# A change to a kernel

A Trainium2 kernel in Tile for eight cores. Each change is traced through the code before it is run; then its result is given, and at the end why.

## The inputs

From the reference program:

~~~python
D_MODEL = 1024
BATCH = 1
SEQ = 512
DEPTH = 2
GRID_W = 64
NA_HEADS = 8
NA_HEAD_DIM = 64
NA_WIN_ROWS = 8
NA_WIN_COLS = 16
NA_W = NA_HEADS * NA_HEAD_DIM
RET_HEADS = 4
RET_QK_DIM = 128
RET_V_DIM = 256
RET_CHUNK = 128
RET_QK_W = RET_HEADS * RET_QK_DIM
RET_V_W = RET_HEADS * RET_V_DIM
ROPE_BASE = 10000.0
IN_SIZES = (NA_W, NA_W, NA_W, RET_QK_W, RET_QK_W, RET_V_W, RET_V_W, D_MODEL, D_MODEL)
IN_SPLITS = tuple(int(s) for s in np.cumsum(IN_SIZES)[:-1])
D_IN = int(sum(IN_SIZES))
D_FF = 2816
CONV_W = 3
PLE_DIM = 256
LN_EPS = 1e-5
GN_EPS = 1e-6
DEEPNORM_ALPHA = (2.0 * DEPTH) ** 0.25
DEEPNORM_BETA = (8.0 * DEPTH) ** -0.25
kernel_name = "hybrid_na2d_retention_deepnorm_encoder"
_drawn_inputs = setup_float32
def setup_float32(seed: int = 0) -> dict:
    key = jax.random.key(0)
    ks = jax.random.split(key, 20)
    f32 = jnp.float32
    nrm = lambda k, shape: jax.random.normal(k, shape, f32)
    beta = DEEPNORM_BETA
    col_scale = np.ones((D_IN,), np.float32)
    col_scale[2 * NA_W:3 * NA_W] = beta
    v0 = 3 * NA_W + 2 * RET_QK_W
    col_scale[v0:v0 + RET_V_W] = beta
    gam = 1.0 - 2.0 ** (-5.0 - np.arange(RET_HEADS))
    base_logit = jnp.asarray(np.log(gam / (1.0 - gam)), f32)
    return {
        "x": nrm(ks[0], (BATCH, SEQ, D_MODEL)),
        "p": nrm(ks[1], (DEPTH, BATCH, SEQ, PLE_DIM)),
        "w_in": nrm(ks[2], (DEPTH, D_MODEL, D_IN)) * (D_MODEL ** -0.5) * jnp.asarray(col_scale),
        "na_rpb": 0.02 * nrm(ks[3], (DEPTH, NA_HEADS, 2 * NA_WIN_ROWS - 1, 2 * NA_WIN_COLS - 1)),
        "ret_decay_f": base_logit + 0.01 * nrm(ks[4], (DEPTH, RET_HEADS)),
        "ret_decay_b": base_logit + 0.01 * nrm(ks[5], (DEPTH, RET_HEADS)),
        "w_branch_a": nrm(ks[6], (DEPTH, NA_W, D_MODEL)) * (NA_W ** -0.5) * beta,
        "w_branch_b": nrm(ks[7], (DEPTH, RET_V_W, D_MODEL)) * (RET_V_W ** -0.5) * beta,
        "w_out": nrm(ks[8], (DEPTH, D_MODEL, D_MODEL)) * (D_MODEL ** -0.5) * beta,
        "ln1_g": 1.0 + 0.02 * nrm(ks[9], (DEPTH, D_MODEL)),
        "ln1_b": 0.02 * nrm(ks[10], (DEPTH, D_MODEL)),
        "w_up": nrm(ks[11], (DEPTH, D_MODEL, 2 * D_FF)) * (D_MODEL ** -0.5) * beta,
        "conv_w": nrm(ks[12], (DEPTH, CONV_W, 2 * D_FF)) * (CONV_W ** -0.5),
        "conv_b": 0.02 * nrm(ks[13], (DEPTH, 2 * D_FF)),
        "w_down": nrm(ks[14], (DEPTH, D_FF, D_MODEL)) * (D_FF ** -0.5) * beta,
        "w_ple_gate": nrm(ks[15], (DEPTH, D_MODEL, D_MODEL)) * (D_MODEL ** -0.5),
        "w_ple_proj": nrm(ks[16], (DEPTH, PLE_DIM, D_MODEL)) * (PLE_DIM ** -0.5) * beta,
        "ln2_g": 1.0 + 0.02 * nrm(ks[17], (DEPTH, D_MODEL)),
        "ln2_b": 0.02 * nrm(ks[18], (DEPTH, D_MODEL)),
    }
def setup_float32(seed=0):
    import zlib
    import numpy as np
    out = dict(_drawn_inputs(seed))
    spreads = {}
    factors = {'na_rpb': 54.139,
     'ret_decay_f': 22.664,
     'ret_decay_b': 22.888,
     'w_branch_a': 5.787,
     'conv_b': 8.0}
    for name, (base, spread) in spreads.items():
        noise = np.random.default_rng([zlib.crc32(name.encode()), seed]).standard_normal(out[name].shape)
        drawn = base * np.exp(spread * noise) if base else spread * noise
        out[name] = __import__('jax').numpy.asarray(drawn.astype(out[name].dtype))
    for name, factor in factors.items():
        out[name] = (out[name] * factor).astype(out[name].dtype)
    return out
def setup_inputs():
    return {k: jnp.asarray(v).astype(jnp.bfloat16) for k, v in setup_float32(0).items()}
~~~

## The kernel

This version passes the check below. Lines that stand in the diff are not repeated here, as marked.

~~~python
import math
import numpy as np
import ml_dtypes
import concourse.bass as bass
import concourse.tile as tile
from concourse import mybir
BF = mybir.dt.bfloat16
F32 = mybir.dt.float32
ACT = mybir.ActivationFunctionType
ALU = mybir.AluOpType
AX = mybir.AxisListType
ET = mybir.EngineType
GROUPS = [list(range(8))]
ALPHA = (2.0 * 2) ** 0.25
FF = 352
FFC = ((0, 128), (128, 128), (256, 96))
LN_EPS, GN_EPS = 1e-5, 1e-6
NEG = -1e30
LNX = "natural_log_exp_and_others"
def input_shard_spec():
    eight = ("core_a", "core_b", "hbm")
    return {
        "w_down": (None, eight, None),
        "w_ple_gate": (None, None, eight),
        "w_ple_proj": (None, None, eight),
        "na_rpb": (None, eight, None, None),
    }
def _tables():
    bf = ml_dtypes.bfloat16
    p = np.arange(128)
    ident = np.eye(128, dtype=np.float32)
    perm = (p[:, None] == (p[None, :] + 64) % 128).astype(np.float32)
    mean = np.full((128, 128), 1.0 / 256.0, np.float32)
    same = p[:, None] % 64 == p[None, :] % 64
    pair = np.where(same, 0.5, 0.0).astype(np.float32)
    diff = np.where(same, np.where(p[:, None] < 64, 0.5, -0.5), 0.0).astype(np.float32)
    inv = 10000.0 ** (-np.arange(64, dtype=np.float32) / np.float32(64))
    ang = np.arange(512, dtype=np.float32)[None, :] * inv[p % 64][:, None]
    trig = np.stack([np.cos(ang), np.sin(ang) * np.where(p < 64, -1.0, 1.0)[:, None]], 1)
    delta = np.arange(896, dtype=np.float32)[None, :] - p[:, None].astype(np.float32) - 384.0
    m, u = np.arange(31), np.arange(127)
    onehot = (m[:, None] + u[None, :] == 78).astype(np.float32)
    c = np.arange(64)
    cs = np.clip(c - 8, 0, 48)
    inside = (c[None, :] >= cs[:, None]) & (c[None, :] < cs[:, None] + 16)
    mask = np.where(inside, 0.0, NEG).astype(np.float32)
    return (np.concatenate([ident, perm, mean], 1).astype(bf), np.concatenate([pair, diff], 1), trig.astype(bf),
            delta.astype(np.float32), onehot.astype(bf), mask)
def kernel(tc, ins, outs):
    nc = tc.nc
    V, S, PE = nc.vector, nc.scalar, nc.tensor
# ... lines 52 to 59 stand in the diff
            tc.psum_pool(name="ps", bufs=8) as pp, \
            tc.manual_schedule(engines={ET.PE, ET.Activation, ET.DVE, ET.SP, ET.Pool}):
        def bank(name, shape=(128, 512), dt=F32):
# ... lines 63 to 85 stand in the diff
            W[l][key] = t
            return t
        def kview(t):
            return t.rearrange("(k p) n -> p k n", p=128)
        def load_qk(l):
            wi = kview(ins["w_in"][l])
            t = wtile(l, "qk", [128, 8, 128])
            paced(t[:, :, 0:64], wi[:, :, bass.ds(pid * 64, 64)])
            paced(t[:, :, 64:128], wi[:, :, bass.ds(pid * 64 + 512, 64)])
        def load_r(l, which):
            wi = kview(ins["w_in"][l])
            if "r" not in W[l]:
                wtile(l, "r", [128, 8, 384])
            off = (head * 128 + 1536, head * 128 + 2048, pid * 128 + 3584)[which]
            paced(W[l]["r"][:, :, which * 128:which * 128 + 128], wi[:, :, bass.ds(off, 128)])
        def load_v(l):
            wi = kview(ins["w_in"][l])
            t = wtile(l, "v", [128, 8, 192])
            paced(t[:, :, 0:64], wi[:, :, bass.ds(pid * 64 + 1024, 64)])
            paced(t[:, :, 64:192], wi[:, :, bass.ds(pid * 128 + 2560, 128)])
        def load_gate(l):
            wi = kview(ins["w_in"][l])
            t = wtile(l, "gate", [128, 8, 256])
            for s in range(2):
                paced(t[:, :, s * 128:s * 128 + 128], wi[:, :, bass.ds(pid * 128 + 4608 + s * 1024, 128)])
        def load_a(l):
            t = wtile(l, "a", [128, 4, 1024], "a")
            for i in range(4):
                paced(t[:, i, :], kview(ins["w_branch_a"][l])[:, i, :])
        def load_sq(l, key, src):
            t = wtile(l, key, [128, 8, 1024], key)
            for k in range(8):
                paced(t[:, k, :], kview(ins[src][l])[:, k, :])
        def load_up(l):
            wu = kview(ins["w_up"][l])
            t = wtile(l, "up", [128, 8, 2 * FF], "up")
            for s in range(2):
                for i in range(2):
                    paced(t[:, 4 * i:4 * i + 4, s * FF:(s + 1) * FF], wu[:, 4 * i:4 * i + 4, bass.ds(pid * FF + s * 2816, FF)])
        def load_pg(l):
            t = wtile(l, "pg", [128, 8, 128])
            paced(t[:], kview(ins["w_ple_gate"][l]))
        def load_dn(l):
            t = wtile(l, "dn", [128, 3, 1024], "dn")
            for i, (o, n) in enumerate(FFC):
# ... lines 131 to 141 stand in the diff
                        for (o, i), s in zip(pairs, cc.sems)]
                for (o, _), s, inc in zip(pairs, cc.sems, incs):
                    cc.wait_inc(s, inc, acquire=[o])
        def warm(n):
# ... lines 146 to 151 stand in the diff
                tr = bank("tr", (128, 2, 2, 64), BF)
                for jj in range(2):
                    j = 2 * h + jj
                    PE.transpose(tr[:, jj, :, :], src[:, j * 128:(j + 1) * 128], ident)
                t = ap.tile([128, 4, 64], BF, name=f"xo{h}", tag=f"xo{h}")
                (V.tensor_copy if h else S.copy)(
                    t[:].rearrange("p (h j) t -> p h j t", h=2), tr[:].rearrange("p j h t -> p h j t"))
                xo.append(t)
# ... lines 160 to 219 stand in the diff
            PE.transpose(rt[:, 0:15], rpb[:, l, :], ident[0:15, 0:15])
            rT = cp.tile([31, 15], BF, name=f"rT{l}")
            V.tensor_copy(rT[:], rt[:, 0:15])
            be = cp.tile([128, 16, 64], BF, name=f"be{l}")
            V.memset(be[:], 0.0)
            for hf in range(2):
                ep = bank("ep", (64, 32, 16))
                for i in range(32):
                    kc = hf * 32 + i
                    PE.matmul(ep[:, i, 0:15], onehot[:, 63 - kc:127 - kc], rT[:], start=True, stop=True)
                for lo in range(2):
                    V.scalar_tensor_tensor(
                        be[lo * 64:lo * 64 + 64, lo:lo + 15, hf * 32:hf * 32 + 32],
                        ep[:, :, 0:15].rearrange("c k d -> c d k"), 8.0,
                        mask[:, hf * 32:hf * 32 + 32].unsqueeze(1).broadcast_to((64, 15, 32)),
# ... lines 235 to 260 stand in the diff
            for i, (o, n) in enumerate(FFC):
                for s in range(2):
                    PE.transpose(cwp[0:n, i, s, :], cwr[:, s, o:o + n], ident[0:8, 0:8])
            for i, (o, n) in enumerate(FFC):
                V.tensor_copy(cw[0:n, i, :, :], cwp[0:n, i, :, :])
        ppT = []
        def ple_table(l):
            pt = ap.tile([128, 2, 512], BF, name=f"pt{l}", tag="hg")
            for kk in range(2):
                tb = bank("tb", (128, 4, 128), BF)
                for t in range(4):
                    PE.transpose(tb[:, t, :], p_in[:, l, t, kk * 128:kk * 128 + 128], ident)
                S.copy(pt[:, kk, :], tb[:].rearrange("p t n -> p (t n)"))
            pb = bank("pb")
            for kk in range(2):
                PE.matmul(pb[:], wpp[:, l, kk, :], pt[:, kk, :], start=(kk == 0), stop=(kk == 1))
            pr = cp.tile([128, 512], F32, name=f"pr{l}")
            S.mul(pr[:], pb[:], 0.5)
            ppT.append(pr)
        def tok(t):
            return t.rearrange("p (s t) -> p s t", s=8)
        def layer_norm(pieces, ln, l, last, fill=None):
            z = tp.tile([128, 512], F32, name="z", bufs=1)
            st = tp.tile([128, len(pieces), 6], F32, name="st")
            for i, (ps, c) in enumerate(pieces):
                V.tensor_tensor(z[:, c], ps, xa[:, c], op=ALU.add)
                V.bn_stats(st[:, i, :], z[:, c])
            mv = tp.tile([128, 2], F32, name="mv")
            V.bn_aggr(mv[:], st[:].rearrange("p a b -> p (a b)"))
            sb = bank("sb", (128, 4))
            PE.matmul(sb[:, 0:2], pair[:, 0:128], mv[:], start=True, stop=True)
            PE.matmul(sb[:, 2:3], pair[:, 128:256], mv[:, 0:1], start=True, stop=True)
            mm = tp.tile([128, 3], F32, name="mm")
            V.tensor_copy(mm[:], sb[:, 0:3])
            rs = tp.tile([128, 1], F32, name="rs")
            V.scalar_tensor_tensor(rs[:], mm[:, 2:3], mm[:, 2:3], mm[:, 1:2], ALU.mult, ALU.add)
            S.activation(rs[:], rs[:], ACT.Ln, bias=cb[:, 0:1])
            S.activation(rs[:], rs[:], ACT.Exp, scale=-0.5)
            g, b = grep[:, ln * 2, l, :], grep[:, ln * 2 + 1, l, :]
            t = tp.tile([128, 512], F32, name="t", bufs=1)
            V.scalar_tensor_tensor(t[:], z[:], mm[:, 0:1], g, ALU.subtract, ALU.mult)
            y = tp.tile([128, 512], BF, name="y", bufs=1)
            for c in (slice(0, 256), slice(256, 512)):
                V.scalar_tensor_tensor(y[:, c], t[:, c], rs[:], b[:, c], ALU.mult, ALU.add)
            if last:
                return y
            xk = gather_x(y)
            nxa = ap.tile([128, 512], F32, name="xa", tag="xa", bufs=2)
            V.scalar_tensor_tensor(t[:], t[:], rs[:], b, ALU.mult, ALU.add)
# ... lines 310 to 316 stand in the diff
            w = W[l]
            pT = ap.tile([128, 4, 512], BF, name="pT")
            sd = ap.tile([128, 4, 512], BF, name="sd")
            at = ap.tile([128, 4608], BF, name="at", tag="r2a")
            rbs = [at[:, 512 * i:512 * i + 512] for i in range(2)]
# ... lines 322 to 331 stand in the diff
                PE.matmul(sc[:], qT[:, t * 128:t * 128 + 128], kT, start=True, stop=False)
                PE.matmul(sc[:], ident, bias_t[l][:, 7 - 2 * t:15 - 2 * t, :], start=False, stop=True)
                return sc
            smx = {}
            def softmax_a(t, sc):
                mx = tp.tile([128, 1], F32, name="mx", bufs=4)
                V.tensor_reduce(mx[:], sc[:], AX.X, ALU.max)
                V.tensor_scalar(mx[:], mx[:], -0.125, None, ALU.mult)
                pe = tp.tile([128, 512], BF, name="pe", bufs=4)
                sm = tp.tile([128, 1], F32, name="sm", bufs=4)
                S.activation(pe[:], sc[:], ACT.Exp, bias=mx[:], scale=0.125, accum_out=sm[:])
                smx[t] = (pe, sm)
            def softmax_b(t):
                pe, sm = smx[t]
                V.reciprocal(sm[:], sm[:])
                V.tensor_scalar(pe[:], pe[:], sm[:], None, ALU.mult)
            def rotate_b(i):
                rr = bank("rr")
                PE.matmul(rr[:], perm, rbs[i], start=True, stop=True)
                t1 = tp.tile([128, 512], BF, name="rt1", bufs=1)
                V.tensor_tensor(t1[:], rbs[i], trig[:, 0, :], op=ALU.mult)
                t2 = tp.tile([128, 512], BF, name="rt2", bufs=1)
# ... lines 354 to 359 stand in the diff
            S.copy(rbs[0], rq[:])
# ... lines 361 to 366 stand in the diff
            softmax_b(0)
            s2, s3 = scores(2), scores(3)
            softmax_a(2, s2)
            softmax_b(1)
            softmax_a(3, s3)
            for t in range(4):
                vp = bank("vp", (128, 192))
                for i, k in enumerate(KORD):
                    for e in range(2):
                        PE.matmul(vp[e * 64:e * 64 + 64, :], xk(k, 2 * t + e, 1), w["v"][:, k, :],
                                  start=(i == 0), stop=(i == 7))
# ... lines 378 to 383 stand in the diff
            for j in range(4):
# ... lines 385 to 424 stand in the diff
            oc = tp.tile([128, 8, 64], BF, name="oc", bufs=1)
            osq = tp.tile([128, 8, 64], BF, name="osq", bufs=1)
            for e in range(2):
                V.tensor_tensor(oc[:, e::2, :], o[:, e::2, :], gs[:], op=ALU.subtract)
                V.tensor_tensor(osq[:, e::2, :], oc[:, e::2, :], oc[:, e::2, :], op=ALU.mult)
            gv = bank("gv", (128, 4, 64))
            for e in range(2):
                PE.matmul(gv[:], mean_m, osq[:, e::2, :], start=(e == 0), stop=(e == 1))
            rst = tp.tile([128, 4, 64], F32, name="rst", bufs=1)
            S.activation(rst[:], gv[:], ACT.Ln, bias=cb[:, 1:2])
            S.activation(rst[:], rst[:], ACT.Exp, scale=-0.5)
            ab = bank("ab", (128, 8, 64))
            for j in range(8):
                for r in range(4):
                    PE.matmul(ab[:, j, :], w["a"][:, r, j * 128:j * 128 + 128], ya2[:, r, :],
                              start=(r == 0), stop=(r == 3))
            yb = tp.tile([128, 8, 64], BF, name="yb", bufs=1)
            V.tensor_tensor(oc[:], oc[:], sg, op=ALU.mult)
            for e in range(2):
                V.tensor_tensor(yb[:, e::2, :], oc[:, e::2, :], rst[:], op=ALU.mult)
# ... lines 445 to 451 stand in the diff
                    for r in (0, 2, 4, 6, 1, 3, 5, 7):
                        PE.matmul(bb[:, j, :], w["b"][:, r, (4 * q + j) * 128:(4 * q + j) * 128 + 128], yb[:, r, :],
                                  start=(r == 0), stop=(r == 7))
# ... lines 455 to 465 stand in the diff
                ple_table(0)
                ple_table(1)
            hg = ap.tile([128, 3, 512], BF, name="hg", tag="hg")
            def conv(up, i, s, n):
                c = cw[0:n, i, s, :]
                t = tp.tile([128, 512], F32, name="ct", tag=f"ct{s}")
                S.activation(t[0:n, :], up[0:n, :], ACT.Identity, bias=c[:, 6 + l:7 + l], scale=c[:, l * 3 + 1:l * 3 + 2])
                V.scalar_tensor_tensor(t[0:n, 1:512], up[0:n, 0:511], c[:, l * 3:l * 3 + 1], t[0:n, 1:512], ALU.mult, ALU.add)
                V.scalar_tensor_tensor(t[0:n, 0:511], up[0:n, 1:512], c[:, l * 3 + 2:l * 3 + 3], t[0:n, 0:511], ALU.mult, ALU.add)
                return t
            for i, (o_, n) in enumerate(FFC):
                ups = [bank("up"), bank("up")]
                order = [(s, k) for s in range(2) for k in KORD]
# ... lines 479 to 486 stand in the diff
                S.activation(ga[0:n, :], ta[0:n, :], ACT.Gelu_apprx_tanh)
                V.tensor_tensor(hg[0:n, i, :], ga[0:n, :], tb_[0:n, :], op=ALU.mult)
# ... lines 489 to 495 stand in the diff
            r2 = [ap.tile([128, 8, 320], BF, name="r2a", tag="r2a"), ap.tile([128, 8, 256], BF, name="r2b", tag="r2b")]
            for pc, dst in enumerate((sa, sb_)):
                for s in range(8):
                    dp = bank("dp", (128, 256))
                    for i, (o_, n) in enumerate(FFC):
                        for hf in range(2):
                            c0 = hf * 512 + pc * 256
# ... lines 503 to 508 stand in the diff
                zp = bank("zp", (128, 256))
                for r in range(8):
                    PE.matmul(zp[:], ident, r2[pc][:, r, 0:256], start=(r == 0), stop=False, skip_group_check=True)
                for cc in range(2):
                    for hf in range(2):
                        r = hf * 4 + pc * 2 + cc
                        PE.matmul(zp[hf * 64:hf * 64 + 64, cc * 128:cc * 128 + 128], r2[0][:, r, 256:320], ident,
                                  start=False, stop=True, skip_group_check=True)
# ... lines 517 to 523 stand in the diff
                exchange([(ro[c][:], y[:, c * 256:c * 256 + 256]) for c in range(2)], repeat="R p f -> S p R f")
                dst = outs[0][0].rearrange("(r t) (h f) -> h t r f", r=8, h=2)
                for c in range(2):
                    for hf in range(2):
                        dma(out=dst[hf][:, :, c * 256:c * 256 + 256], in_=ro[c][hf * 64:hf * 64 + 64, :, :])
~~~

## The check

Each version is built for the chip and then run in the instruction-level simulator with its race detector on. The run must end, and the outputs must be finite and agree with the reference within bounds. A version can fail by a data race, a semaphore race, a deadlock, NaN or inf, wrong values, a read of memory that it has not written, or a refusal by the build. The simulator fills memory that was never written with NaN and refuses most reads of bytes that still belong to an earlier tile. Tile gives a tile its slot at its first write; tiles of one tag take their slots in the order in which the code first writes them, while other ready work may be reordered; a deadlock over slots is found when the kernel is built.

## Change 1, to the kernel above

~~~diff
--- before.py
+++ after.py
@@ -52,8 +52,6 @@
     names = ("c_small", "c_pair", "c_trig", "c_delta", "c_onehot", "c_mask")
     c_small, c_pair, c_trig, c_delta, c_onehot, c_mask = [
         nc.inline_tensor(a, name=n) for a, n in zip(_tables(), names)]
-    pid = nc.sync.partition_id()
-    head = pid // 2
     dma = nc.sync.dma_start
     with tc.sbuf_pool(name="wt", bufs=1) as wp, tc.sbuf_pool(name="cst", bufs=1) as cp, \
             tc.sbuf_pool(name="act", bufs=1) as ap, tc.sbuf_pool(name="tmp", bufs=2) as tp, \
@@ -63,23 +61,31 @@
             return pp.tile(list(shape), dt, name=name, tag="bank")
         S.preload_act_table_set(LNX)
         x = ins["x"]
-        x_own = cp.tile([128, 512], BF, name="x_own")
-        for hf in range(2):
-            dma(out=x_own[hf * 64:hf * 64 + 64, :], in_=x[0, bass.ds(pid * 64, 64), hf * 512:hf * 512 + 512])
         small = cp.tile([128, 384], BF, name="small")
-        dma(out=small[:], in_=c_small[:, :])
+        x_in = ap.tile([128, 4, 1024], BF, name="x_in", tag="r2a")
+        for t in range(4):
+            dma(out=x_in[:, t, :], in_=x[0, t * 128:t * 128 + 128, :])
+            if t == 0:
+                dma(out=small[:], in_=c_small[:, :])
         ident, perm, mean_m = small[:, 0:128], small[:, 128:256], small[:, 256:384]
+        pid = nc.sync.partition_id()
+        head = pid // 2
         cb = cp.tile([128, 4], F32, name="cb")
         V.memset(cb[:, 0:1], LN_EPS)
         V.memset(cb[:, 1:2], GN_EPS)
         V.memset(cb[:, 2:3], -0.5 * math.log(128.0))
         W = [dict() for _ in range(2)]
         flight = []
-        def paced(out, in_):
+        def hold(i, name):
+            tc.add_manual_dep(i.ins, name, mybir.DependencyInfo(
+                mybir.DependencyClass.Sync, mybir.DependencyReason.DATA), reason="pace loads")
+        gate_on = []
+        def paced(out, in_, depth=3):
             i = dma(out=out, in_=in_)
-            if len(flight) >= 3:
-                tc.add_manual_dep(i.ins, flight[-3], mybir.DependencyInfo(
-                    mybir.DependencyClass.Sync, mybir.DependencyReason.DATA), reason="pace loads")
+            if len(flight) >= depth:
+                hold(i, flight[-depth])
+            while gate_on:
+                hold(i, gate_on.pop())
             flight.append(i.ins.name)
         def wtile(l, key, shape, tag=None):
             t = wp.tile(shape, BF, name=f"{key}{l}", tag=tag or f"{key}{l}")
@@ -131,11 +137,40 @@
                 paced(t[0:n, i, :], ins["w_down"][l][o:o + n, :])
         load_qk(0)
         onehot = cp.tile([31, 127], BF, name="onehot")
+        mask = cp.tile([64, 64], F32, name="mask")
+        rpb = cp.tile([15, 2, 31], BF, name="rpb")
+        dec = cp.tile([128, 2, 2], BF, name="dec")
+        delta = ap.tile([128, 896], F32, name="delta", tag="r1")
+        trig = cp.tile([128, 2, 512], BF, name="trig")
+        pair = cp.tile([128, 256], F32, name="pair")
+        x_own = cp.tile([128, 512], BF, name="x_own")
         dma(out=onehot[:], in_=c_onehot[:, :])
-        mask = cp.tile([64, 64], F32, name="mask")
         dma(out=mask[:], in_=c_mask[:, :])
-        rpb = cp.tile([15, 2, 31], BF, name="rpb")
         dma(out=rpb[:], in_=ins["na_rpb"].rearrange("l h a b -> a (l h) b"))
+        load_r(0, 0)
+        dma(out=trig[:], in_=c_trig[:, :, :])
+        load_r(0, 1)
+        for i, nm in enumerate(("ret_decay_f", "ret_decay_b")):
+            dma(out=dec[:, i, :], in_=ins[nm][:, bass.ds(head, 1)].rearrange("l o -> o l").partition_broadcast(128))
+        dma(out=delta[:], in_=c_delta[:, :])
+        load_v(0)
+        load_r(0, 2)
+        load_gate(0)
+        for hf in range(2):
+            dma(out=x_own[hf * 64:hf * 64 + 64, :], in_=x[0, bass.ds(pid * 64, 64), hf * 512:hf * 512 + 512])
+        dma(out=pair[:], in_=c_pair[:, :])
+        load_a(0)
+        grep = cp.tile([128, 4, 2, 512], BF, name="grep")
+        def load_grep(i, nm):
+            for hf in range(2):
+                dma(out=grep[hf * 64:hf * 64 + 64, i, :, :],
+                    in_=ins[nm][:, hf * 512:hf * 512 + 512].partition_broadcast(64))
+        load_grep(0, "ln1_g")
+        load_grep(1, "ln1_b")
+        load_sq(0, "b", "w_branch_b")
+        cwr = cp.tile([8, 2, FF], BF, name="cwr")
+        p_in = ap.tile([128, 2, 4, 256], BF, name="p_in", tag="pin")
+        wpp = cp.tile([128, 2, 2, 128], BF, name="wpp")
         def exchange(pairs, **pattern):
             with tc.collective(replica_groups=GROUPS, shared_outs=[o for o, _ in pairs], sems=len(pairs)) as cc:
                 incs = [cc.remote_dma_broadcast_einops(o, i, remote_sem=s, **pattern)
@@ -146,6 +181,9 @@
             wb = bank("warm")
             for i in range(n):
                 PE.matmul(wb[:, 0:384], ident, small[:], start=True, stop=True)
+        def x_views(xT):
+            views = [t[:].rearrange("p r (k t) -> p r k t", k=4) for t in xT]
+            return lambda k, a=0, n=8: views[(k % 4) // 2][:, a:a + n, (k // 4) * 2 + k % 2, :]
         def gather_x(src):
             xo, xT = [], []
             for h in range(2):
@@ -160,60 +198,19 @@
                 xT.append(ap.tile([128, 8, 256], BF, name=f"xT{h}", tag=f"xT{h}"))
             exchange([(xT[h][:], xo[h][:].rearrange("p k t -> p (k t)")) for h in range(2)],
                      repeat="R p f -> S p R f")
-            views = [t[:].rearrange("p r (k t) -> p r k t", k=4) for t in xT]
-            return lambda k, a=0, n=8: views[(k % 4) // 2][:, a:a + n, (k // 4) * 2 + k % 2, :]
+            return x_views(xT)
         KORD = (0, 1, 4, 5, 2, 3, 6, 7)
-        xk = gather_x(x_own)
-        xa = ap.tile([128, 512], F32, name="xa", tag="xa", bufs=2)
-        V.tensor_scalar(xa[:], x_own[:], ALPHA, None, ALU.mult)
-        for w in range(2):
-            load_r(0, w)
-        load_v(0)
-        trig = cp.tile([128, 2, 512], BF, name="trig")
-        dma(out=trig[:], in_=c_trig[:, :, :])
-        dec = cp.tile([128, 2, 2], BF, name="dec")
-        for i, nm in enumerate(("ret_decay_f", "ret_decay_b")):
-            for l in range(2):
-                dma(out=dec[:, i, l:l + 1], in_=ins[nm][l:l + 1, bass.ds(head, 1)].partition_broadcast(128))
-        load_r(0, 2)
-        delta = ap.tile([128, 896], F32, name="delta", tag="r1")
-        dma(out=delta[:], in_=c_delta[:, :])
-        load_gate(0)
-        pair = cp.tile([128, 256], F32, name="pair")
-        dma(out=pair[:], in_=c_pair[:, :])
-        cwr = cp.tile([8, 2, FF], BF, name="cwr")
-        for s in range(2):
-            for l in range(2):
-                dma(out=cwr[l * 3:l * 3 + 3, s, :], in_=ins["conv_w"][l][:, bass.ds(pid * FF + s * 2816, FF)])
-            dma(out=cwr[6:8, s, :], in_=ins["conv_b"][:, bass.ds(pid * FF + s * 2816, FF)])
-        load_a(0)
-        load_sq(0, "b", "w_branch_b")
-        load_sq(0, "o", "w_out")
-        grep = cp.tile([128, 4, 2, 512], BF, name="grep")
-        for i, nm in enumerate(("ln1_g", "ln1_b", "ln2_g", "ln2_b")):
-            for hf in range(2):
-                dma(out=grep[hf * 64:hf * 64 + 64, i, :, :],
-                    in_=ins[nm][:, hf * 512:hf * 512 + 512].partition_broadcast(64))
-        load_up(0)
-        load_pg(0)
-        p_in = ap.tile([128, 2, 4, 256], BF, name="p_in", tag="pin")
-        wpp = cp.tile([128, 2, 2, 128], BF, name="wpp")
-        for l in range(2):
-            dma(out=p_in[:, l, :, :], in_=ins["p"][l, 0].rearrange("(t p) n -> p t n", p=128))
-            dma(out=wpp[:, l, :, :], in_=kview(ins["w_ple_proj"][l]))
-        load_dn(0)
-        load_qk(1)
-        load_r(1, 0)
-        load_r(1, 1)
-        load_v(1)
-        load_r(1, 2)
-        load_gate(1)
-        load_pg(1)
-        load_a(1)
-        load_sq(1, "b", "w_branch_b")
-        load_sq(1, "o", "w_out")
-        load_up(1)
-        load_dn(1)
+        xT = [ap.tile([128, 8, 256], BF, name=f"xT{h}", tag=f"xT{h}") for h in range(2)]
+        for t in range(4):
+            for h in range(2):
+                tr = bank("tr", (128, 4, 128), BF)
+                for kk in range(4):
+                    j = (kk // 2) * 4 + 2 * h + kk % 2
+                    PE.transpose(tr[:, kk, :], x_in[:, t, j * 128:j * 128 + 128], ident)
+                (V.tensor_copy if h else S.copy)(
+                    xT[h][:, 2 * t:2 * t + 2, :].rearrange("p r (k t) -> p r k t", k=4),
+                    tr[:].rearrange("p k (r t) -> p r k t", r=2))
+        xk = x_views(xT)
         bias_t = []
         def bias_table(l):
             rt = bank("rt", (31, 16), BF)
@@ -235,26 +232,26 @@
                         ALU.mult, ALU.add)
             bias_t.append(be)
         dec_t = []
-        def decay_tables():
+        lg = cp.tile([128, 4], F32, name="lg")
+        nlg = cp.tile([128, 2], F32, name="nlg")
+        def decay_logs():
             sp = cp.tile([128, 4], F32, name="sp")
             decv = dec[:].rearrange("p a l -> p (a l)")
-            lg = cp.tile([128, 4], F32, name="lg")
             S.activation(sp[:], decv, ACT.Abs)
             S.activation(sp[:], sp[:], ACT.Exp, scale=-1.0)
             S.activation(sp[:], sp[:], ACT.Ln, bias=1.0)
             V.tensor_scalar(lg[:], decv, 0.0, None, ALU.min)
             V.tensor_tensor(lg[:], lg[:], sp[:], op=ALU.subtract)
-            nlg = cp.tile([128, 2], F32, name="nlg")
             V.tensor_scalar(nlg[:], lg[:, 2:4], -1.0, None, ALU.mult)
-            for l in range(2):
-                t1 = ap.tile([128, 896], F32, name="t1", tag="s2a")
-                V.tensor_scalar(t1[:], delta[:], 0.0, lg[:, l:l + 1], ALU.max, ALU.mult)
-                t2 = ap.tile([128, 896], F32, name="t2", tag="r2a")
-                V.tensor_scalar(t2[:], delta[:], 0.0, nlg[:, l:l + 1], ALU.min, ALU.mult)
-                V.tensor_tensor(t1[:], t1[:], t2[:], op=ALU.add)
-                dt_ = cp.tile([128, 896], BF, name=f"dt{l}")
-                S.activation(dt_[:], t1[:], ACT.Exp, bias=cb[:, 2:3])
-                dec_t.append(dt_)
+        def decay_table(l):
+            t1 = ap.tile([128, 896], F32, name="t1", tag="s2a")
+            V.tensor_scalar(t1[:], delta[:], 0.0, lg[:, l:l + 1], ALU.max, ALU.mult)
+            t2 = ap.tile([128, 896], F32, name="t2", tag="s2b")
+            V.tensor_scalar(t2[:], delta[:], 0.0, nlg[:, l:l + 1], ALU.min, ALU.mult)
+            V.tensor_tensor(t1[:], t1[:], t2[:], op=ALU.add)
+            dt_ = cp.tile([128, 896], BF, name=f"dt{l}")
+            S.activation(dt_[:], t1[:], ACT.Exp, bias=cb[:, 2:3])
+            dec_t.append(dt_)
         cw = cp.tile([128, 3, 2, 8], F32, name="cw")
         def conv_table():
             cwp = bank("cwp", (128, 3, 2, 8), BF)
@@ -310,7 +307,6 @@
             V.tensor_scalar(nxa[:], t[:], ALPHA, None, ALU.mult)
             return xk, nxa
         bias_table(0)
-        decay_tables()
         send1 = ap.tile([128, 8, 192], BF, name="send1")
         V.memset(send1[64:128, :, 128:192], 0.0)
         for l in range(2):
@@ -322,10 +318,12 @@
             ros = [at[:, 1024 + 512 * i:1536 + 512 * i] for i in range(2)]
             qT, kT = at[0:64, 2048:2560], at[0:64, 2560:3072]
             vs = at[:, 3072:3840].rearrange("p (t n) -> p t n", t=4)
+            flight_pe = []
             def proj(wt, lo):
                 b_ = bank("proj")
                 for i, k in enumerate(KORD):
-                    PE.matmul(b_[:], wt[:, k, lo:lo + 128], xk(k), start=(i == 0), stop=(i == 7))
+                    mmi = PE.matmul(b_[:], wt[:, k, lo:lo + 128], xk(k), start=(i == 0), stop=(i == 7))
+                flight_pe.append(mmi.ins.name)
                 return b_
             def scores(t):
                 sc = bank("sc")
@@ -354,6 +352,11 @@
                 V.tensor_tensor(t2[:], rr[:], trig[:, 1, :], op=ALU.mult)
                 V.tensor_tensor(ros[i], t1[:], t2[:], op=ALU.add)
             qkp = proj(w["qk"], 0)
+            if l == 1:
+                gate_on.append(flight_pe[-1])
+                load_sq(1, "o", "w_out")
+                load_up(1)
+                load_dn(1)
             S.copy(qT, qkp[0:64, :])
             V.tensor_copy(kT, qkp[64:128, :])
             rq = proj(w["r"], 0)
@@ -361,6 +364,8 @@
             s0, s1 = scores(0), scores(1)
             softmax_a(0, s0)
             softmax_a(1, s1)
+            if l == 0:
+                decay_logs()
             rk = proj(w["r"], 128)
             rotate_b(0)
             S.copy(rbs[1], rk[:])
@@ -378,6 +383,8 @@
                 if t == 0:
                     rotate_b(1)
                 S.copy(vs[:, t, :], vp[:])
+                if l == 0 and t == 0:
+                    decay_table(0)
             softmax_b(2)
             softmax_b(3)
             spp = []
@@ -385,40 +392,64 @@
                 sp_ = bank("sp_")
                 PE.matmul(sp_[:], ros[1][:, j * 128:j * 128 + 128], ros[0], start=True, stop=True)
                 V.tensor_tensor(sd[:, j, :], sp_[:], dec_t[l][:, 384 - 128 * j:896 - 128 * j], op=ALU.mult)
+            for t in range(4):
+                tb = bank("ptb", (128, 4, 128), BF)
+                for kk in range(4):
+                    PE.transpose(tb[:, kk, :], smx[t][0][:, kk * 128:kk * 128 + 128], ident)
+                (S.copy if t % 2 else V.tensor_copy)(pT[:, :, t * 128:t * 128 + 128], tb[:])
             gp = proj(w["r"], 256)
             th = tp.tile([128, 512], F32, name="th", tag="ct0")
             S.activation(th[:], gp[:], ACT.Exp, scale=-1.0)
             S.activation(th[:], th[:], ACT.Ln, bias=1.0)
             S.activation(th[:], th[:], ACT.Exp, scale=-1.0)
             V.tensor_tensor(send1[:, :, 64:128], tok(gp[:]), tok(th[:]), op=ALU.mult)
-            for t in range(4):
-                tb = bank("ptb", (128, 4, 128), BF)
-                for kk in range(4):
-                    PE.transpose(tb[:, kk, :], smx[t][0][:, kk * 128:kk * 128 + 128], ident)
-                (S.copy if t % 2 else V.tensor_copy)(pT[:, :, t * 128:t * 128 + 128], tb[:])
+            yap = bank("yap", (64, 512))
+            for kk in range(4):
+                PE.matmul(yap[:], vs[:, kk, 0:64], pT[:, kk, :], start=(kk == 0), stop=(kk == 3))
+            V.tensor_copy(send1[0:64, :, 128:192], tok(yap[:]))
             op_ = bank("op_")
             for j in range(4):
                 PE.matmul(op_[:], vs[:, j, 64:192], sd[:, j, :], start=(j == 0), stop=(j == 3))
             S.copy(send1[:, :, 0:64], tok(op_[:]))
-            yap = bank("yap", (64, 512))
-            for kk in range(4):
-                PE.matmul(yap[:], vs[:, kk, 0:64], pT[:, kk, :], start=(kk == 0), stop=(kk == 3))
-            V.tensor_copy(send1[0:64, :, 128:192], tok(yap[:]))
             r1 = ap.tile([128, 8, 192], BF, name="r1", tag="r1")
             exchange([(r1[:], send1[:])], rearrange="R p S f -> S p R f")
+            if l == 0:
+                xa = ap.tile([128, 512], F32, name="xa", tag="xa", bufs=2)
+                V.tensor_scalar(xa[:], x_own[:], ALPHA, None, ALU.mult)
+                decay_table(1)
             sendg = ap.tile([128, 8, 128], BF, name="sendg")
-            for s in range(2):
-                gb = proj(w["gate"], s * 128)
+            rg = ap.tile([128, 8, 128], BF, name="rg")
+            o, sg = r1[:, :, 0:64], r1[:, :, 64:128]
+            gs = bank("gs", (128, 4, 64))
+            def sigmoid(s, gb):
                 e = tp.tile([128, 512], F32, name="ge", tag=f"ct{s}")
                 S.activation(e[:], gb[:], ACT.Exp, scale=-1.0)
                 S.activation(e[:], e[:], ACT.Ln, bias=1.0)
                 S.activation(sendg[:, :, s * 64:s * 64 + 64], tok(e[:]), ACT.Exp, scale=-1.0)
-            rg = ap.tile([128, 8, 128], BF, name="rg")
+            sigmoid(0, proj(w["gate"], 0))
+            g1 = bank("proj")
+            for i, k in enumerate(KORD):
+                if i == 4:
+                    for e in range(2):
+                        PE.matmul(gs[:], mean_m, o[:, e::2, :], start=(e == 0), stop=(e == 1))
+                mmi = PE.matmul(g1[:], w["gate"][:, k, 128:256], xk(k), start=(i == 0), stop=(i == 7))
+                if i == 0 and l == 0:
+                    gate_on.append(mmi.ins.name)
+                    load_sq(0, "o", "w_out")
+                    load_up(0)
+                    for s in range(2):
+                        for ll in range(2):
+                            dma(out=cwr[ll * 3:ll * 3 + 3, s, :], in_=ins["conv_w"][ll][:, bass.ds(pid * FF + s * 2816, FF)])
+                        dma(out=cwr[6:8, s, :], in_=ins["conv_b"][:, bass.ds(pid * FF + s * 2816, FF)])
+                    for ll in range(2):
+                        dma(out=p_in[:, ll, :, :], in_=ins["p"][ll, 0].rearrange("(t p) n -> p t n", p=128))
+                        dma(out=wpp[:, ll, :, :], in_=kview(ins["w_ple_proj"][ll]))
+                    load_pg(0)
+                    load_grep(2, "ln2_g")
+                    load_grep(3, "ln2_b")
+                    load_dn(0)
+            sigmoid(1, g1)
             exchange([(rg[:], sendg[:])], rearrange="R p S f -> S p R f")
-            o, sg = r1[:, :, 0:64], r1[:, :, 64:128]
-            gs = bank("gs", (128, 4, 64))
-            for e in range(2):
-                PE.matmul(gs[:], mean_m, o[:, e::2, :], start=(e == 0), stop=(e == 1))
             ya2 = ap.tile([128, 4, 64], BF, name="ya2")
             S.copy(ya2[0:64, :, :], r1[0:64, 0::2, 128:192])
             S.copy(ya2[64:128, :, :], r1[0:64, 1::2, 128:192])
@@ -445,7 +476,6 @@
             m_a = tp.tile([128, 8, 64], BF, name="m_a", bufs=1)
             V.tensor_tensor(m_a[:], ab[:], rg[:, :, 0:64], op=ALU.mult)
             mg = tp.tile([128, 8, 64], BF, name="mg", bufs=1)
-            yp = bank("yp")
             for q in range(2):
                 bb = bank("bb", (128, 4, 64))
                 for j in range(4):
@@ -455,11 +485,14 @@
                 qs = slice(4 * q, 4 * q + 4)
                 V.tensor_tensor(mg[:, qs, :], bb[:], rg[:, qs, 64:128], op=ALU.mult)
                 V.tensor_tensor(mg[:, qs, :], mg[:, qs, :], m_a[:, qs, :], op=ALU.add)
-            for k in range(8):
-                for hf in range(2):
-                    PE.matmul(yp[hf * 64:hf * 64 + 64, :], mg[:, k, :], w["o"][:, k, hf * 512:hf * 512 + 512],
-                              start=(k == 0), stop=(k == 7))
-            xk, xa = layer_norm([(yp[:], slice(0, 512))], 0, l, False)
+            yps = [bank("yp", (128, 256)) for _ in range(2)]
+            for pc in range(2):
+                for k in range(8):
+                    for hf in range(2):
+                        c0 = hf * 512 + pc * 256
+                        PE.matmul(yps[pc][hf * 64:hf * 64 + 64, :], mg[:, k, :], w["o"][:, k, c0:c0 + 256],
+                                  start=(k == 0), stop=(k == 7))
+            xk, xa = layer_norm([(yps[pc][:], slice(pc * 256, pc * 256 + 256)) for pc in range(2)], 0, l, False)
             S.preload_act_table(ACT.Gelu_apprx_tanh)
             if l == 0:
                 conv_table()
@@ -479,8 +512,19 @@
                 if i == 0:
                     order = [(s, k) for g in range(2) for s in range(2) for k in KORD[4 * g:4 * g + 4]]
                 for s, k in order:
-                    PE.matmul(ups[s][0:n, :], w["up"][:, k, s * FF + o_:s * FF + o_ + n], xk(k),
-                              start=(k == 0), stop=(k == 7))
+                    mmi = PE.matmul(ups[s][0:n, :], w["up"][:, k, s * FF + o_:s * FF + o_ + n], xk(k),
+                                    start=(k == 0), stop=(k == 7))
+                    if l == 0 and i == 0 and not gate_on and len(W[1]) == 0:
+                        gate_on.append(mmi.ins.name)
+                        load_qk(1)
+                        for which in range(2):
+                            load_r(1, which)
+                        load_v(1)
+                        load_r(1, 2)
+                        load_gate(1)
+                        load_a(1)
+                        load_sq(1, "b", "w_branch_b")
+                        load_pg(1)
                 ta = conv(ups[0], i, 0, n)
                 ga = tp.tile([128, 512], BF, name="ga")
                 tb_ = conv(ups[1], i, 1, n)
@@ -489,7 +533,6 @@
             pgp = proj(w["pg"], 0)
             pth = tp.tile([128, 512], F32, name="pth", tag="ct0")
             S.activation(pth[:], pgp[:], ACT.Tanh, scale=0.5)
-            S.preload_act_table_set(LNX)
             sa = ap.tile([128, 8, 320], BF, name="sa", tag="s2a")
             sb_ = ap.tile([128, 8, 256], BF, name="sb_", tag="s2b")
             V.scalar_tensor_tensor(sa[:, :, 256:320], tok(pth[:]), 1.0, tok(ppT[l][:]), ALU.add, ALU.mult)
@@ -503,6 +546,9 @@
                             PE.matmul(dp[hf * 64:hf * 64 + 64, :], hg[0:n, i, s * 64:s * 64 + 64],
                                       w["dn"][0:n, i, c0:c0 + 256], start=(i == 0), stop=(i == 2))
                     (S.copy if s % 2 else V.tensor_copy)(dst[:, s, 0:256], dp[:])
+            S.preload_act_table_set(LNX)
+            if l == 0:
+                bias_table(1)
             exchange([(r2[0][:], sa[:]), (r2[1][:], sb_[:])], rearrange="R p S f -> S p R f")
             pieces = []
             for pc in range(2):
@@ -517,7 +563,6 @@
                 pieces.append((zp[:], slice(pc * 256, pc * 256 + 256)))
             if l == 0:
                 xk, xa = layer_norm(pieces, 1, l, False)
-                bias_table(1)
             else:
                 y = layer_norm(pieces, 1, l, True)
                 ro = [ap.tile([128, 8, 256], BF, name=f"ro{c}", tag=f"xT{c}") for c in range(2)]
~~~

### Trace

1. Hunks in order.
   - `pid`/`head` move below the x loads. `x_own` is loaded later. New `x_in` [128,4,1024] BF uses tag "r2a". `paced` gains `gate_on` holds.
   - Constants and layer-0 loads are reordered; both `dec` layers come from one DMA. `grep`, `cwr`, `p_in` and `wpp` are declared early and partly filled later.
   - `x_views` is split out, and `xT` is built locally from `x_in` by 16 PE transposes per `h`, replacing the first exchange.
   - `decay_tables` splits into `decay_logs` and `decay_table(l)`; `t2` moves from "r2a" to "s2b".
   - Layer-1 loads are gated and spread. The `ptb` transposes and `yap` move. `decay_table(1)` follows the r1 exchange. `gs` matmuls sit inside the `g1` chain. `yp` splits into two banks. `bias_table(1)` and `preload_act_table_set(LNX)` move.

2. Does the local `xT` hold the gathered layout? `j = (kk // 2) * 4 + 2 * h + kk % 2`. For h=1, kk=3, j=7. `x_views` for k=7 picks view (7%4)//2=1 and column group (7//4)*2+1=3, which is kk=3. For h=0, kk=2, j=4; k=4 gives view 0, group 2. Tokens: t=3 fills ranks 6 and 7, with 128 columns split "(r t)", r=2, so token 3*128+64 lands in r=7, t=0. All ranks 0..7 are written over t=0..3 before `proj` reads. The transposes write 128 unit-step BF elements per slice, even and word-aligned, 1024 bytes in one bank, so the PSUM two-slot rule for narrow transposes places each element correctly.

3. Tag "r2a": `x_in` is 8192 B, `at` is 9216 B, so the slot does not grow. `at` is first written by `S.copy(qT, qkp[0:64, :])`, after all transposes in PE order; Tile orders the release. `t2` in "s2b" takes 3584 B against 4096 B for `sb_`; `t1` in "s2a" takes 3584 B against 5120 B for `sa`. Both users finish before `sa`/`sb_`. No space change.

4. `dec`: `ins[nm][:, bass.ds(head, 1)]` is [2,1], rearranged to [1,2], broadcast over 128. The `grep` load shows that the broadcast prepends a dimension ([2,512] to [64,2,512]), so this source is [128,1,2] against [128,2]. The former load was [128,1,1] against [128,1], so a unit dimension was accepted. The source's last dimension is strided; the Trainium skill's DMA page says that becomes one descriptor per element, about 256 here, which is legal. `dec` viewed "(a l)" gives columns 0,1 forward and 2,3 backward, matching `lg[:, l:l + 1]` and `nlg` from `lg[:, 2:4]`. A small residual doubt stays on the builder's shape check.

5. `delta` has tag "r1" in `ap`, and so does `r1`. Code order is: `delta` loaded, `decay_table(0)` reads it, `exchange([(r1[:], send1[:])]...)` writes r1, then `decay_table(1)` reads `delta` again. Is the slot taken under a live reader, or is there a circular wait? r1's slot needs delta's release, which depends on every reader, the two later DVE reads included. On DVE before those reads stand the copy of `yap` into `send1`, `V.tensor_scalar(xa[:], x_own[:], ...)`, and `t1`/`t2` writes. Their slots are freed by layer 0's `t1` and `t2` users. None reads r1.
   Does the exchange's place in the code hold DVE back? The removed code answers for slots: `load_a(1)`, on tag "a" with one buffer, was issued before any layer-0 read of `w["a"]`, and that version passed. So a writer may wait on a reader written later on another engine. There the SP queue stood at `load_a(1)` until layer 0's `ab`, which needed `ya2` from r1; hence the exchange that filled r1 could not sit behind SP. The exchange body's lines do not show its engine, but nothing printed puts it on DVE. The cycle does not form: DVE reads `delta`, the release follows, r1 is granted, peers write.

6. Could a peer write r1 while this core still reads `delta`? `shared_outs=[o ...]` makes r1 an output of the collective, and its grant follows the release. The same mechanism guards `r2[0]`, which replaces locally read `at` in "r2a". No unordered access shows.

7. Gates. At layer 0, `gate_on.append(mmi.ins.name)` names the first `g1` matmul, and the next `paced` call pops it. That matmul needs only `w["gate"]` and `xT`, both loaded earlier on SP. The first `gs` matmul (i=4) waits for r1, after the gate matmul; SP's later loads do not stand before the gate weights. At the first `up` matmul, `not gate_on and len(W[1]) == 0` holds once; `load_qk(1)` fills W[1], so the second trip skips. Tags "a" and "b" were read earlier in PE order. At l=1, `gate_on` names the last qk matmul, then "o", "up", "dn" reload, whose layer-0 readers precede it. No gate depends on its own load.

8. Are late loads written before their readers? `cwr`, `p_in`, `wpp`, `pg`, grep rows 2,3 and `dn` are all issued in the g1 loop of l=0; `conv_table`, `ple_table`, `proj(w["pg"], 0)` and the second `layer_norm` come after. `w = W[l]` is the same dictionary, so keys added later are visible. `cwr` rows 0..7 are filled: 0-2, 3-5, 6-7. `xa` is assigned at l=0 before `layer_norm` uses it. `dec_t` and `bias_t` get entry 1 before l=1.

9. PSUM: `gs` and `g1` are distinct banks, so starting the `gs` group mid-chain clears no `g1` bits. `gs` gets its slot at its first write, after `g1`; no more than eight banks stay live. In `yps`, hf=0 writes quadrants 0-1 and hf=1 quadrants 2-3, so each `start` at k=0 clears only its own half; 512 columns are covered as 0-255 and 256-511 for each hf. `layer_norm` takes two pieces, as it did for `zp`.

10. `S.preload_act_table_set(LNX)` now follows the `dp` copies; Tanh still precedes it, and `Exp`/`Ln` of the second norm follow it. `bias_table(1)` uses loaded `rpb`, `onehot`, `mask` and frees its banks before `zp`.

11. No certain fault was found. The riskiest new access is `decay_table(1)` reading `delta` after r1's exchange in code; the release over all readers, with no DVE predecessor tied to r1, closes it. Lesser doubts are the unseen engine of the exchange and the `dec` shape. A pass is expected.

Verdict before the run: it passes the check (chance of passing: 77 in 100).

### Result

The version passed the check.

## Why change 1 passed

A near version was refused by the build:

~~~text
ValueError: Not enough space for pool "tmp" with 27.5625 kb per partition, max_allocated=0 in MemoryType.SB. There was 25.1875 kb per partition left
Pool allocated at kernel.py:67
~~~

From that version to this one:

~~~diff
--- before.py
+++ after.py
@@ -63,5 +63,5 @@
         x = ins["x"]
         small = cp.tile([128, 384], BF, name="small")
-        x_in = ap.tile([128, 4, 1024], BF, name="x_in", tag="s2a")
+        x_in = ap.tile([128, 4, 1024], BF, name="x_in", tag="r2a")
         for t in range(4):
             dma(out=x_in[:, t, :], in_=x[0, t * 128:t * 128 + 128, :])
~~~

The place that could most easily break was space. `x_in` is a new tile of [128, 4, 1024] bf16, 4 × 1024 × 2 = 8192 bytes (8 KiB) per partition, in a kernel whose SBUF is almost full. By the rule on pool tags, a tag's slot is sized to its largest tile.

`tag="r2a"` keeps it free. That tag already holds `at`, [128, 4608] bf16 = 9216 bytes, so 8192 bytes add nothing. The lifetimes fit too: `at` is first written by `S.copy(qT, qkp[0:64, :])`, and the `qkp` matmuls read `xT`, which the transposes of `x_in` fill.

The near version used `tag="s2a"`. The largest printed tile there is `sa`, [128, 8, 320] bf16 = 5120 bytes; `t1`, [128, 896] F32, is 3584. The slot would grow from 5120 to 8192 bytes, 3 KiB. The message reports "tmp" needing 27.5625 kb with 25.1875 kb left, a shortage of 2.375 KiB. Taking back 3 KiB leaves 28.1875 kb, so "tmp" fits with 0.625 KiB to spare. The shortage appears at "tmp", though the growth is in "act", which is opened before it.

The late read of `delta` under tag "r1" by `decay_table(1)` also held: `r1` gets the slot only after that read, and `shared_outs` names `r1`.

On a chip. No chip run of this version is shown, and a pass in the simulator leaves that open.

The trace in hindsight. The forecast was right, and step 3 decided it: 8192 bytes under a 9216-byte slot is the very fact that the near version lacks. Step 3's other sizes recount correctly: 3584 against 4096 and 5120.

Step 1's count of 16 PE transposes per `h` recounts too: four trips of `t` with four of `kk`. Step 7 is false in a side remark, that `xT` was loaded on SP: `S.copy` and `V.tensor_copy` fill `xT` from the transposes' banks, and `x_in` and `w["gate"]` are loaded there. Its conclusion stands, since those copies depend on no gated load. 

Step 5 rested partly on the unseen engine of `exchange` and on an inference from the old SP queue. The pass settles that no build-time cycle over "r1" forms, and that the `dec` source shape of step 4 is accepted. Step 6's ordering was clean under the race detector.

To carry over. When a new tile is placed under an existing tag of a nearly full SBUF, compare its bytes per partition with the largest tile of that tag: only growth beyond it costs space, and the refusal may name a pool opened later.
